# A change to a kernel

A Trainium2 kernel in Tile. Each change is traced through the code before it is run; then its result is given, and at the end why.

## The inputs

From the reference program:

~~~python
D_MODEL = 1024
BATCH = 1
SEQ = 256
DEPTH = 1
N_MIXERS = 3
N_LAYERS_A = len(range(0, DEPTH, N_MIXERS))
N_LAYERS_B = len(range(1, DEPTH, N_MIXERS))
N_LAYERS_C = len(range(2, DEPTH, N_MIXERS))
DEEPNORM_ALPHA = (2.0 * DEPTH) ** 0.25
DEEPNORM_BETA = (8.0 * DEPTH) ** -0.25
LN_EPS = 1e-5
A_HEADS = 8
A_HEAD_DIM = D_MODEL // A_HEADS
MOBA_BLOCK = 256
MOBA_TOPK = 3
MOBA_Q_CHUNK = 16
REL_BUCKETS = 32
REL_MAX_DIST = 128
B_GROUPS = 8
B_WIDTH = 2 * D_MODEL
B_CHUNK = 128
C_HEADS = 4
C_KEY_DIM = D_MODEL // 2
C_VAL_DIM = D_MODEL
C_DK = C_KEY_DIM // C_HEADS
C_DV = C_VAL_DIM // C_HEADS
C_GATE_RANK = 16
C_GATE_NORMALIZER = 16.0
C_CHUNK = 64
C_IN_WIDTH = 2 * C_KEY_DIM + 2 * C_VAL_DIM + C_GATE_RANK
N_EXPERTS = 32
TOP_K = 4
D_EXPERT = D_MODEL
SWIGLU_LIMIT = 7.0
SWIGLU_ALPHA = 1.702
MOE_ROW_BLOCK = 128
MIX_WIDTH = D_MODEL
HGRN_WIDTH = MIX_WIDTH // 2
HGRN_HEADS = 4
HGRN_HEAD_DIM = HGRN_WIDTH // HGRN_HEADS
CONV_WIDTH = MIX_WIDTH - HGRN_WIDTH
CONV_K = 3
def setup_inputs(seed=0):
    out = dict(first_inputs(seed))
    for name, value in second_inputs(seed + 1).items():
        if name != "x":
            out[name + "_2"] = value
    return out
def setup_inputs(seed=0):
    import zlib
    import numpy as np
    out = dict(_drawn_inputs(seed))
    spreads = {}
    factors = {'moe_b_gate_up': 8.0, 'moe_b_down': 7.851, 'hgrn_norm_g_2': 2.713}
    for name, (base, spread) in spreads.items():
        noise = np.random.default_rng([zlib.crc32(name.encode()), seed]).standard_normal(out[name].shape)
        drawn = base * np.exp(spread * noise) if base else spread * noise
        out[name] = __import__('jax').numpy.asarray(drawn.astype(out[name].dtype))
    for name, factor in factors.items():
        out[name] = (out[name] * factor).astype(out[name].dtype)
    return out
~~~

## The kernel

This version passes the check below. Parts that the changes do not touch are left out, as marked.

~~~python
import math
from contextlib import ExitStack
import numpy as np
import concourse.bass as bass
import concourse.tile as tile
from concourse import mybir
from concourse._compat import with_exitstack
F32 = mybir.dt.float32
F32R = mybir.dt.float32r
I32 = mybir.dt.int32
U32 = mybir.dt.uint32
U8 = mybir.dt.uint8
# ... lines 13 to 16 left out
PSUM = bass.MemoryType.PSUM
DRAM = bass.MemoryType.DRAM
P = 128
D = 1024
T = 256
NT = T // P
KT = D // P
NH = 8
NE = 32
TOPK = 4
FF = 1024
CAP = 64
NB = 2
# ... lines 30 to 69 left out
def block_kernel(ctx: ExitStack, tc: tile.TileContext, a: dict, out: bass.AP, dbg=None):
# ... lines 71 to 76 left out
    const = ctx.enter_context(tc.tile_pool(name="const", bufs=1))
    wa = ctx.enter_context(tc.tile_pool(name="wa", bufs=SLOTS_A))
    pools = {}
    dram = ctx.enter_context(tc.tile_pool(name="dram", bufs=1, space=DRAM))
# ... lines 81 to 88 left out
    def load_rows(t, w, r0, n):
        cols = w.shape[1]
# ... lines 91 to 113 left out
    for e in range(NE + 1):
        gu = [(("gu", e, c), load_rows, (w_gu[e], c * 256, 2)) for c in range(4) if e < NE]
        dn = [(("dn", e - 1, c), load_rows, (w_dn[e - 1], c * 512, 4)) for c in range(2) if e > 0]
        loads += dn + gu if e == OVF_AT else gu + dn
# ... lines 118 to 128 left out
    tiles = {}
# ... lines 130 to 150 left out
    hpool = mid.enter_context(tc.tile_pool(name="hpool", bufs=1))
    h1 = hpool.tile([P, NT, D], F32, name="h1")
    G = hpool.tile([P, NT, NE], F32, name="G")
    sel = hpool.tile([P, NT, NE], F32, name="sel")
    R = hpool.tile([P, NT, NE], F32, name="R")
# ... lines 156 to 158 left out
    oh4 = [hpool.tile([P, TOPK, NE], F32, name=f"oh4{tt}") for tt in range(NT)]
# ... lines 160 to 163 left out
    for tt in range(NT):
# ... lines 165 to 173 left out
    wr = const.tile([P, KT, NE], F32, name="wr")
    br = const.tile([1, NE], F32, name="br")
    bgu = const.tile([96, 2 * FF], BF16, name="bgu")
    selb = const.tile([96, NE], BF16, name="selb")
# ... lines 178 to 184 left out
    R_LNG, R_LNB, R_PMIX, R_PFFN, R_NMIX, R_NFFN = (0, 1), (2, 3), 4, 5, 6, 7
# ... lines 186 to 211 left out
    with ExitStack() as c1:
        p1 = c1.enter_context(tc.tile_pool(name="p1", bufs=1))
        ps = c1.enter_context(tc.tile_pool(name="ps1", bufs=1, space=PSUM))
# ... lines 215 to 268 left out
        for tt in range(NT):
            for g in range(2):
                pt = ps.tile([P, 4, P], F32, name="xtp", tag="v", bufs=2)
                for j in range(4):
                    kt = 4 * g + j
                    nc.tensor.transpose(pt[:, j, :], xtok[:, tt, kt * P:(kt + 1) * P], ident)
                dh = xTh[:, 4 * g:4 * g + 4, tt * P:(tt + 1) * P]
                nc.scalar.copy(dh, pt)
                V.tensor_sub(xTl[:, 4 * g:4 * g + 4, tt * P:(tt + 1) * P], pt, f32(dh))
        def turn_bias():
            for g in range(NH // 2):
                pb = ps.tile([P, 512], F32, name="pbr", tag="qk", bufs=2)
                hs = slice(2 * g, 2 * g + 2)
                mm(pb, rev, brev[:, hs, :].rearrange("p h c -> p (h c)"), start=True, stop=True)
                V.tensor_copy(bias[:, hs, :].rearrange("p h c -> p (h c)"), pb)
# ... lines 284 to 290 left out
        def split(pool, piece, shape, tag=None):
            if tag:
                both = pool.tile([P, 2] + shape, F32R, name="hilo", tag=tag)
                hi, lo = both[:, 0], both[:, 1]
            else:
                hi = pool.tile([P] + shape, F32R, name="hi", tag="hi", bufs=3)
                lo = pool.tile([P] + shape, F32R, name="lo", tag="lo", bufs=3)
# ... lines 298 to 314 left out
        def attend(h, qT, kT):
            hl = h % 4
            S = ps.tile([P, 512], F32, name="S", tag="s")
            mm(S[:, 0:256], qT[:, hl, P:T], kT[:, hl, :], start=True, stop=True)
            mm(S[:, 256:384], qT[:, hl, 0:P], kT[:, hl, 0:P], start=True, stop=True)
# ... lines 320 to 333 left out
            pt = ps.tile([P, 512], F32, name="pT", tag="pt")
            nc.tensor.transpose(pt[:, 0:P], L[:, 256:384], ident)
            nc.tensor.transpose(pt[:, P:2 * P], L[:, 0:P], ident)
            nc.tensor.transpose(pt[:, 2 * P:3 * P], L[:, P:2 * P], ident)
            nc.scalar.copy(pT, pt[:, 0:384])
            o = ps.tile([P, 512], F32, name="oT", tag="o")
            sl = slice(hl * P, (hl + 1) * P)
# ... lines 341 to 344 left out
        for g in range(2):
            qkT = []
            for s in range(2):
                w = weight(("qkv", s, g), 2 if g == s == 0 else 5)
                w = w.rearrange("p (k c) -> p k c", c=512)
                for m in range(4):
                    pq = ps.tile([P, T], F32, name="pq", tag="qk", bufs=2)
                    proj_ch(p1, w, m, xTh, xTl, pq)
                    if m == 0:
                        qkT.append(p1.tile([P, 4, T], F32, name="qkT", tag="qkT", bufs=2))
                    nc.scalar.copy(qkT[s][:, m, :], pq)
# ... lines 356 to 359 left out
            pv = [ps.tile([P, 512], F32, name=f"pv{i}", tag="v", bufs=2) for i in range(NT)]
            proj_tok(p1, w, xTh, xTl, pv)
            for tt in range(NT):
                V.tensor_copy(vt[:, tt, :], pv[tt])
# ... lines 364 to 366 left out
        in_order.enter_context(tc.manual_schedule(engines={ET.SP}))
        lnr = []
        for k in range(4):
            pr = ps.tile([P, 512], F32, name="lnr", tag=("m", "s", "pt", "o")[k])
            bcast_row(pr, (R_LNG, R_LNB)[k // 2][0], k % 2)
            lnr.append(pr)
        wo = [weight(("ao", g), 0).rearrange("p (k c) -> p k c", c=D) for g in range(2)]
        pump(first_moe + 4)
        acc = [[ps.tile([P, 512], F32, name=f"ao{tt}{j}", tag=("v", "qk")[tt], bufs=2)
# ... lines 376 to 378 left out
        def out_proj(kt, hi, lo, tt, h, first, last):
            sl = slice(tt * P, (tt + 1) * P)
            mm3(acc[tt][h], oTh[:, kt, sl], oTl[:, kt, sl], hi[:, halves(h)], lo[:, halves(h)],
                first, last)
        def stats(tt):
            st = p1.tile([P, 2, 6], F32, name="lnst", tag="lnst", bufs=2)
            mv = p1.tile([P, 4], F32, name="lnmv", tag="lnmv", bufs=2)
            for h in range(2):
                u = h1[:, tt, halves(h)]
                V.scalar_tensor_tensor(u, xtok[:, tt, halves(h)], ALPHA, acc[tt][h],
# ... lines 389 to 412 left out
        def turn(tt, hT, g):
            pt = ps.tile([P, 4, P], F32, name="htp", tag="v", bufs=2)
            for j in range(4):
                kt = 4 * g + j
                nc.tensor.transpose(pt[:, j, :], h1[:, tt, kt * P:(kt + 1) * P], ident)
            nc.scalar.copy(hT[:, 4 * g:4 * g + 4, :], pt)
        def logits(hT):
            lg = ps.tile([P, NE], F32, name="lg", tag="qk", bufs=2)
# ... lines 421 to 424 left out
        def choose(tt, lg):
            lgs = p1.tile([P, NE], F32, name="lgs", tag="lgs", bufs=2)
# ... lines 427 to 434 left out
            V.tensor_tensor(oh4[tt], iota[:, None, 0:NE].to_broadcast([P, TOPK, NE]),
                            tf[:, 0:TOPK, None].to_broadcast([P, TOPK, NE]), op=OP.is_equal)
# ... lines 437 to 443 left out
        rest = {}
        for kt in range(SHARED, KT):
            rest[kt] = split(p1, wo[kt // 4][:, kt % 4, :], [D], {3: "xTh", 4: "xTl"}.get(kt))
        for h in range(2):
            for kt in range(SHARED, KT):
                out_proj(kt, *rest[kt], 0, h, False, kt == KT - 1)
        for h in range(2):
            for kt in reversed(range(SHARED, KT)):
                out_proj(kt, *rest[kt], 1, h, False, kt == SHARED)
        in_order.enter_context(tc.manual_schedule(engines={ET.PE, ET.DVE, ET.Activation}))
        s0, s1 = stats(0), stats(1)
        next(s0), next(s0), next(s0)
        n0 = scaled(0, next(s0))
        next(n0), next(n0), next(s1), next(s1), next(s1)
        hT = [p1.tile([P, KT, P], F32, name="hT", tag="qkT", bufs=2) for _ in range(NT)]
        turn(0, hT[0], 0)
        turn(0, hT[0], 1)
        n1 = scaled(1, next(s1))
        lg0 = logits(hT[0])
        next(n1)
        turn(1, hT[1], 0)
        next(n1)
        turn(1, hT[1], 1)
        lg1 = logits(hT[1])
        choose(0, lg0)
        pp = ps.tile([P, NT, NE], F32, name="pp", tag="m")
        mm(pp[:, 0, :], tri, sel[:, 0, :], start=True, stop=True)
        V.scalar_tensor_tensor(R[:, 0, :], pp[:, 0, :], 1.0, sel[:, 0, :], op0=OP.add, op1=OP.mult)
        choose(1, lg1)
        mm(pp[:, 1, :], ones, sel[:, 0, :], start=True, stop=False)
        mm(pp[:, 1, :], tri, sel[:, 1, :], start=False, stop=True)
# ... lines 475 to 494 stand in the diff
            V.tensor_scalar(cnt, cnt, float(CAP), float(NE), op0=OP.is_gt, op1=OP.mult)
            V.tensor_copy(cnti, cnt)
            for tt in range(NT):
                nm = p2.tile([P, 2], F32, name="nm", tag="nm", bufs=2)
                V.tensor_scalar(nm[:, 0:1], top[tt][:, 0:1], -1.0, None, op0=OP.mult)
                g4 = p2.tile([P, TOPK], F32, name="g4", tag="g4", bufs=2)
                act(g4, top[tt][:, 0:TOPK], AF.Exp, bias=nm[:, 0:1], scale=1.0,
                    accum_out=nm[:, 1:2])
                V.reciprocal(nm[:, 1:2], nm[:, 1:2])
                V.tensor_scalar(g4, g4, nm[:, 1:2], None, op0=OP.mult)
                V.tensor_tensor(oh4[tt], oh4[tt], g4[:, :, None].to_broadcast([P, TOPK, NE]),
                                op=OP.mult)
                V.tensor_reduce(G[:, tt, :], oh4[tt].rearrange("p k e -> p e k"), axis=AX.X,
                                op=OP.add)
        def forget_bounds():
            V.tensor_sub(lb, prm[:, 0, 20:24], prm[:, 0, 20:24])
            act(lb, lb, AF.Exp)
            sm = p2.tile([P, 4], F32, name="sm", tag="g4", bufs=2)
            V.reciprocal(sm, lb)
            V.tensor_mul(sm, sm, lb)
            V.tensor_sub(lb, sm, sm)
# ... lines 516 to 529 stand in the diff
        batches = {}
        AHEAD = SLOTS_A + len(IN_B) - 1
        def make_batch(b):
            oh = p2.tile([P, NT, NB, CAP], F32, name="oh", tag="oh", bufs=2)
            es = slice(b * NB, (b + 1) * NB)
            for tt in range(NT):
                V.tensor_tensor(oh[:, tt], iota[:, None, 1:CAP + 1].to_broadcast([P, NB, CAP]),
# ... lines 537 to 543 stand in the diff
                        mm(pg[:, j, :], h1[:, tt, kt * P:(kt + 1) * P],
                           oh[:, tt].rearrange("p e s -> p (e s)"),
                           start=(tt == 0), stop=(tt == NT - 1))
                (nc.scalar.copy if kk else V.tensor_copy)(xs[:, 4 * kk:4 * kk + 4, :], pg)
            batches[b] = [xs, oh]
        def weigh_batch(b):
            xs, oh = batches[b]
            wt = p2.tile([P, NT, NB, CAP], F32, name="wt", tag="wt")
            es = slice(b * NB, (b + 1) * NB)
# ... lines 553 to 559 stand in the diff
            wT = p2.tile([P, T], F32, name="wT", tag="wT", bufs=2)
            V.tensor_copy(wT, pw)
            batches[b] = [xs, wT]
        def swiglu(dst, pg, pu):
            gt = p2.tile([P, 512], F32, name="sw_g", tag="sw_g")
            V.tensor_scalar(gt, pg, LIMIT, None, op0=OP.min)
            act(dst, gt, AF.Sigmoid, scale=SW_ALPHA)
            V.tensor_mul(gt, gt, dst)
            V.tensor_scalar(dst, pu, LIMIT, -LIMIT, op0=OP.min, op1=OP.max)
            V.scalar_tensor_tensor(dst, dst, 1.0, gt, op0=OP.add, op1=OP.mult)
# ... lines 570 to 577 stand in the diff
                    c0 = q * FF + h * 512
                    mm(dst[h * CAP:(h + 1) * CAP, :], sel_e, bgu[:, c0:c0 + 512],
                       start=True, stop=False)
            for c in range(4):
                w = weight(("gu", e, c), AHEAD).rearrange("p (k c) -> p k c", c=2 * FF)
                for k in range(2):
                    kt = 2 * c + k
                    for q, dst in ((0, pg), (1, pu)):
                        for h in range(2):
                            c0 = q * FF + h * 512
                            mm(dst[h * CAP:(h + 1) * CAP, :], xs[:, kt, col:col + CAP],
                               w[:, k, c0:c0 + 512], start=False, stop=(kt == KT - 1))
            at = p2.tile([P, 512], F32, name="at", tag="act")
# ... lines 591 to 597 stand in the diff
            nc.any.tensor_copy(aT, pt)
# ... lines 599 to 605 stand in the diff
                    lhs = aT[:, k, c * CAP:(c + 1) * CAP]
                    for h in range(2):
                        mm(pd[h * CAP:(h + 1) * CAP, :], lhs, w[:, k, h * 512:(h + 1) * 512],
                           start=(c == 0 and k == 0), stop=(c == 1 and k == 3))
            if e % 2 == 0:
                ys_pair[e // 2] = p2.tile([P, 2, 512], F32, name="ys", tag="ys")
            ys = ys_pair[e // 2]
            o = (e % 2) * CAP
            for h in range(2):
                (nc.scalar.copy if h else V.tensor_copy)(
                    ys[o:o + CAP, h, :], pd[h * CAP:(h + 1) * CAP, :])
        def combine(lhs, ys, last=False):
# ... lines 618 to 624 stand in the diff
                        V.bn_stats(st2[:, tt, h, :], y[:, tt, cs])
        def overflow():
            n = nc.values_load(cnti[0:1, 0:1], min_val=0, max_val=NE)
            with tc.If(n > 0), tc.For_i(0, n, 1) as e:
                for g in range(2):
                    s0 = CAP + g * P
                    oh = p2.tile([P, NT, P], F32, name="ooh", tag="oh", bufs=2)
                    wt = p2.tile([P, NT, P], F32, name="owt", tag="wt")
                    for tt in range(NT):
                        V.tensor_scalar(oh[:, tt], iota, R[:, tt, bass.ds(e, 1)], float(-s0 - 1),
                                        op0=OP.subtract, op1=OP.is_equal)
                        V.tensor_scalar(wt[:, tt], oh[:, tt], G[:, tt, bass.ds(e, 1)], None,
# ... lines 637 to 655 stand in the diff
                    sel_e = col.to_broadcast([96, P])
                    for q in range(2):
                        for h in range(2):
                            c0 = q * FF + h * 512
                            mm(acc[q][h], sel_e, bgu[:, c0:c0 + 512], start=True, stop=False)
                    for kt in range(KT):
                        for q in range(2):
                            w = p2.tile([P, FF], F32, name="ow", tag="ys")
                            nc.sync.dma_start(
                                w, w_gu[bass.ds(e, 1), kt * P:(kt + 1) * P, q * FF:(q + 1) * FF]
                                .rearrange("o p c -> p (o c)"))
                            for h in range(2):
                                mm(acc[q][h], xs[:, kt, :], w[:, h * 512:(h + 1) * 512],
                                   start=False, stop=(kt == KT - 1))
                    aT = []
                    for h in range(2):
# ... lines 672 to 678 stand in the diff
                        nc.sync.dma_start(w, w_dn[bass.ds(e, 1), kt * P:(kt + 1) * P, :]
                                          .rearrange("o p c -> p (o c)"))
                        for h in range(2):
                            mm(pd[h], aT[kt // 4][:, kt % 4, :], w[:, h * 512:(h + 1) * 512],
                               start=(kt == 0), stop=(kt == KT - 1))
                    ys = xs_tile("oys", [2, 512])
                    for h in range(2):
                        V.tensor_copy(ys[:, h, :], pd[h])
                    combine(wT, ys)
        prev = None
        def finish(e, aT):
            down(e, aT)
            if e % 2 == 1:
                combine(batches.pop(e // NB)[1], ys_pair.pop(e // 2), e == NE - 1)
        make_batch(0)
        in_order.close()
        gates()
        forget_bounds()
        weigh_batch(0)
        for e in range(NE):
            if e == OVF_AT:
                finish(*prev)
                prev = None
                pump(order[("gu", e, 0)] + AHEAD + 1)
                overflow()
                tc.no_sync_barrier()
                make_batch(e // NB)
                weigh_batch(e // NB)
            at = gate_up(e)
            if e == 0:
                start_y()
            if e % NB == NB - 1 and e + 1 < NE and e + 1 != OVF_AT:
                make_batch(e // NB + 1)
                weigh_batch(e // NB + 1)
            if prev is not None:
                finish(*prev)
            prev = (e, transpose_act(at))
        finish(*prev)
    if "y" in dbg:
        nc.sync.dma_start(dbg["y"].rearrange("(n p) d -> p n d", p=P), y)
    mid.close()
    with ExitStack() as c3:
        p3 = c3.enter_context(tc.tile_pool(name="p3", bufs=1, reuse_waits="tile"))
        def pcol(i):
            return prm[:, 0, i:i + 1]
        def fconv(j, tile_):
            if j == 0:
                return prm[:, 0, 40 + tile_:41 + tile_]
            c = (j - 1) * 44 + tile_
            return prm[:, 1, c:c + 1]
        x1 = y
        def split(piece, shape, on_pool=False):
            hi = p3.tile([P] + shape, F32R, name="hi", tag="hi", bufs=3)
            lo = p3.tile([P] + shape, F32R, name="lo", tag="lo", bufs=3)
            nc.scalar.copy(hi, piece)
            (nc.gpsimd if on_pool else V).tensor_sub(lo, piece, f32(hi))
            return hi, lo
        def rms_scale(src_list):
            ss = p3.tile([P, 4], F32, name="ss", tag="ss", bufs=2)
            for i, s in enumerate(src_list):
                junk = p3.tile([P, s.shape[-1]], F32, name="junk", tag="tmpA", bufs=2)
                act(junk, s, AF.Square, accum_out=ss[:, i:i + 1])
            if len(src_list) == 2:
                V.tensor_add(ss[:, 0:1], ss[:, 0:1], ss[:, 1:2])
# ... lines 743 to 749 stand in the diff
                junk = p3.tile([P, 512], F32, name="junk", tag="tmpA", bufs=2)
                act(junk, u[h], AF.Square, accum_out=ss[:, h:h + 1])
                if h == 0:
                    yield
            V.tensor_add(ss[:, 0:1], ss[:, 0:1], ss[:, 1:2])
            act(ss[:, 2:3], ss[:, 0:1], AF.Sqrt, bias=eps_rms, scale=1.0 / D)
            yield
            V.reciprocal(ss[:, 3:4], ss[:, 2:3])
            pts = []
            for h in range(2):
# ... lines 760 to 766 stand in the diff
                yield
            for h in range(2):
                dst = (slice(None), slice(4 * h, 4 * h + 4), slice(tt * P, (tt + 1) * P))
# ... lines 770 to 784 stand in the diff
        def add_normed(psums, tt, pg, dst_fn):
            rs = rms_scale(psums)
            for h in range(2):
                cs = slice(h * 512, (h + 1) * 512)
                tm = p3.tile([P, 512], F32, name="anm", tag="tmpB", bufs=2)
                nc.scalar.mul(tm, psums[h], rs)
# ... lines 791 to 809 stand in the diff
                    parts.append(split(wv[:, 2 * kk:2 * kk + 2, :], [2, 512], True))
                    return
                hi = pm.tile([P, 2, 512], F32R, name="hi3", tag="cx")
                lo = pm.tile([P, 2, 512], F32R, name="lo3", tag="cy")
                nc.scalar.copy(hi, wv[:, 2 * kk:2 * kk + 2, :])
                nc.gpsimd.tensor_sub(lo, wv[:, 2 * kk:2 * kk + 2, :], f32(hi))
                parts.append((hi, lo))
            def proj_v(tt):
                sl = slice(tt * P, (tt + 1) * P)
                for kt in range(KT):
                    hi, lo = parts[kt // 2]
                    mm3(pv[tt], hh[:, kt, sl], hl[:, kt, sl], hi[:, kt % 2, :], lo[:, kt % 2, :],
                        kt == 0, kt == KT - 1)
            def norm2(tt):
                mv = p3.tile([P, 4], F32, name="mv2", tag="mv", bufs=2)
                V.bn_aggr(mv[:, 0:2], st2[:, tt].rearrange("p a b -> p (a b)"))
                act(mv[:, 2:3], mv[:, 1:2], AF.Sqrt, bias=eps_ln, scale=1.0)
                yield
                V.reciprocal(mv[:, 2:3], mv[:, 2:3])
                V.scalar_tensor_tensor(mv[:, 3:4], mv[:, 0:1], -1.0, mv[:, 2:3],
                                       op0=OP.mult, op1=OP.mult)
                u = [x1[:, tt, h * 512:(h + 1) * 512] for h in range(2)]
                act(u[1], u[1], AF.Identity, bias=mv[:, 3:4], scale=mv[:, 2:3])
                V.tensor_scalar(u[0], u[0], mv[:, 0:1], mv[:, 2:3],
                                op0=OP.subtract, op1=OP.mult)
                yield
                for h in range(2):
                    V.tensor_mul(u[h], u[h], lnr[h])
                    V.tensor_add(u[h], u[h], lnr[2 + h])
                    yield
            in_order = tc.manual_schedule(engines={ET.PE, ET.DVE, ET.Activation})
            with in_order:
# ... lines 842 to 848 stand in the diff
                next(m1)
                proj_v(0)
                next(m1), next(m1), next(m1)
                proj_v(1)
            for tt in range(NT):
                nc.any.tensor_copy(vt[:, tt, :], pv[tt])
            if "h2" in dbg:
                nc.sync.dma_start(dbg["h2"].rearrange("(n p) d -> p n d", p=P), x1)
            QP = pm.tile([P, 4, T], F32, name="QP")
            KS = pm.tile([P, 4, T], F32, name="KS")
            TA = pm.tile([P, 4 * T], F32, name="TA")
            TB = pm.tile([P, 2 * T], F32, name="TB")
            PD = pm.tile([P, 3, 4, P], F32, name="PD")
            gs = pm.tile([P, 4, T], F32, name="gs")
            cx = pm.tile([P, 4, T], F32, name="cx")
            cy = pm.tile([P, 4, T], F32, name="cy")
            def sig(src, scale=1.0):
                s = p3.tile([P, T], F32, name="sg", tag="sg", bufs=3)
                act(s, src, AF.Sigmoid, scale=scale)
                return s
            def evac(c, m, pq):
                if c == 1:
                    s = sig(pq)
                    V.tensor_scalar(TA[:, m * T:(m + 1) * T], s, oml[:, m:m + 1], lb[:, m:m + 1],
                                    op0=OP.mult, op1=OP.add)
                    s = sig(pq, -1.0)
                    V.tensor_scalar(KS[:, m, :], s, oml[:, m:m + 1], None, op0=OP.mult)
                elif c == 0:
                    s = sig(pq)
                    V.scalar_tensor_tensor(QP[:, m, :], pq, P ** -0.5, s, op0=OP.mult, op1=OP.mult)
                elif c == 3:
                    s = sig(pq)
                    V.scalar_tensor_tensor(gs[:, m, :], pq, pcol(16 + m), s, op0=OP.mult, op1=OP.mult)
                elif c == 5:
                    nc.scalar.copy(cx[:, m, :], pq)
                elif c == 6:
                    V.tensor_mul(cx[:, m, :], cx[:, m, :], pq)
                    act(cy[:, m, :], cx[:, m, :], AF.Identity, bias=0.0, scale=pcol(24 + 8 + m))
                    V.scalar_tensor_tensor(cy[:, m, 1:T], cx[:, m, 0:T - 1], pcol(24 + 4 + m),
                                           cy[:, m, 1:T], op0=OP.mult, op1=OP.add)
                    V.scalar_tensor_tensor(cy[:, m, 2:T], cx[:, m, 0:T - 2], pcol(24 + m),
                                           cy[:, m, 2:T], op0=OP.mult, op1=OP.add)
                elif c == 4:
                    V.tensor_mul(cy[:, m, :], cy[:, m, :], pq)
            wtile = {}
            def unit(c, m):
                if m == 0:
# ... lines 896 to 902 stand in the diff
                evac(c, m, pq)
            for c in (1, 0):
                for m in range(4):
                    unit(c, m)
            rest = [(c, m) for c in (3, 5, 6, 4) for m in range(4)]
            def some_units(n):
                for _ in range(n):
                    if rest:
# ... lines 911 to 923 stand in the diff
                    if lv < 0:
                        V.tensor_tensor(PD[:, 2 * tt], px,
                                        ident[:, None, :].to_broadcast([P, 4, P]), op=OP.mult)
                    else:
                        V.copy_predicated(PD[:, 2 * tt],
                                          masks[:, lv, None, :].to_broadcast([P, 4, P]), px)
            scores(-1)
            V.tensor_mul(QP.rearrange("p h t -> p (h t)"), QP.rearrange("p h t -> p (h t)"), TA)
            tot, other = TA, TB
            for lv in range(8):
                scores(lv)
                some_units(1)
                if lv == 7:
                    break
                H = 1 << lv
                nb = 4 * T // (2 * H)
                tv = tot[:, 0:2 * nb].rearrange("p (b two) -> p b two", two=2)
                qv = QP.rearrange("p h t -> p (h t)").rearrange("p (b two s) -> p b two s", two=2, s=H)
                kv = KS.rearrange("p h t -> p (h t)").rearrange("p (b two s) -> p b two s", two=2, s=H)
                V.tensor_tensor(qv[:, :, 1, :], qv[:, :, 1, :],
                                tv[:, :, 0:1].to_broadcast([P, nb, H]), op=OP.mult)
                V.tensor_tensor(kv[:, :, 0, :], kv[:, :, 0, :],
                                tv[:, :, 1:2].to_broadcast([P, nb, H]), op=OP.mult)
                V.tensor_tensor(other[:, 0:nb], tv[:, :, 0], tv[:, :, 1], op=OP.mult)
# ... lines 948 to 954 stand in the diff
                    mm(po[:, j, :], vt[:, 0, sl], PD[:, 0:2, h, :], start=True, stop=False)
                    mm(po[:, j, P:T], vt[:, 1, sl], PD[:, 2, h, :], start=False, stop=True)
# ... lines 957 to 970 stand in the diff
                src = mx[:, kt, :] if kt < 4 else cy[:, kt - 4, :]
                nc.scalar.copy(mh[:, kt, :], src)
                V.tensor_sub(ml[:, kt, :], src, f32(mh[:, kt, :]))
            if "mix" in dbg:
# ... lines 975 to 981 stand in the diff
                    sl = slice(tt * P, (tt + 1) * P)
                    for h in range(2):
                        cs = slice(h * 512, (h + 1) * 512)
                        mm3(acc[h], mh[:, kt, sl], ml[:, kt, sl], hi[:, cs], lo[:, cs],
                            kt == 0, kt == KT - 1)
# ... lines 987 to 1004 stand in the diff
                    for kt in range(KT):
                        mm3(pu[:, g, :], hi[:, kt, :], lo[:, kt, :], hh[:, kt, :], hl[:, kt, :],
                            kt == 0, kt == KT - 1)
                cv = []
                for g in range(2):
                    ch = g * NFB + j
                    c = pf.tile([P, T], F32, name=f"cv{g}", tag=f"cv{g}", bufs=2)
                    act(c, pu[:, g, :], AF.Identity, bias=0.0, scale=fconv(2, ch))
                    V.scalar_tensor_tensor(c[:, 1:T], pu[:, g, 0:T - 1], fconv(1, ch), c[:, 1:T],
                                           op0=OP.mult, op1=OP.add)
                    V.scalar_tensor_tensor(c[:, 2:T], pu[:, g, 0:T - 2], fconv(0, ch), c[:, 2:T],
                                           op0=OP.mult, op1=OP.add)
                    cv.append(c)
                s = p3.tile([P, T], F32, name="fsg", tag="sg", bufs=3)
                act(s, cv[0], AF.Sigmoid)
                V.tensor_mul(s, s, cv[0])
                V.tensor_mul(s, s, cv[1])
                ah = pf.tile([P, T], F32R, name="ah", tag="ah", bufs=3)
                al = pf.tile([P, T], F32R, name="al", tag="al", bufs=3)
                nc.scalar.copy(ah, s)
                V.tensor_sub(al, s, f32(ah))
                return ah, al
            def fdown(j, ah, al):
                if j % 4 == 0:
                    wd[0] = weight(("fd", j // 4)).rearrange("p (k c) -> p k c", c=D)
                hi, lo = split(wd[0][:, j % 4, :], [D])
                for tt in range(NT):
                    sl = slice(tt * P, (tt + 1) * P)
                    for h in range(2):
                        cs = slice(h * 512, (h + 1) * 512)
                        mm3(acc[tt][h], ah[:, sl], al[:, sl], hi[:, cs], lo[:, cs],
                            j == 0, j == NFB - 1)
            prev = None
            for j in range(NFB):
                cur = (j, *up(j))
                if prev is not None:
# ... lines 1041 to 1047 stand in the diff
                nc.sync.dma_start(out[0, tt * P:(tt + 1) * P, :], ot)
_INS = ["x", "rel_bias", "a_w_in", "a_w_out", "ln_g", "ln_b", "moe_w_router", "moe_b_router",
        "moe_w_gate_up", "moe_b_gate_up", "moe_w_down", "moe_b_down", "lb_param_2", "w_in_2",
        "w_out_2", "conv_w_2", "ffn_w_up_2", "ffn_conv_w_2", "ffn_w_down_2", "hgrn_norm_g_2",
        "pre_mix_g_2", "post_mix_g_2", "pre_ffn_g_2", "post_ffn_g_2"]
def kernel(**inputs):
    import concourse.bacc as _bacc
    from concourse.bass_utils import run_bass_kernel_spmd as _run
    nc = _bacc.Bacc("TRN2", target_bir_lowering=False, num_devices=1)
    arrays, args = {}, {}
    given = {n: np.ascontiguousarray(inputs[n]) for n in _INS}
    given.update(shape_constants())
    for name, arr in given.items():
        arrays[f"in_{name}_dram"] = arr
        args[name] = nc.dram_tensor(f"in_{name}_dram", arr.shape, mybir.dt.from_np(arr.dtype),
                                    kind="ExternalInput").ap()
    out = nc.dram_tensor("out_0_dram", (1, T, D), F32, kind="ExternalOutput").ap()
    with tile.TileContext(nc) as tc:
        block_kernel(tc, args, out)
    r = _run(nc, [arrays], core_ids=[0])
    return r.results[0]["out_0_dram"]
~~~

## The check

Each version is built for the chip and then run in the instruction-level simulator with its race detector on. The run must end, and the outputs must be finite and agree with the reference within bounds. A version can fail by a data race, a semaphore race, a deadlock, NaN or inf, wrong values, a read of memory that it has not written, or a refusal by the build. The simulator fills memory that was never written with NaN and refuses most reads of bytes that still belong to an earlier tile. Tile gives a tile its slot at its first write; tiles of one tag take their slots in the order in which the code first writes them, while other ready work may be reordered; a deadlock over slots is found when the kernel is built.

## Change 1, to the kernel above

~~~diff
--- before.py
+++ after.py
@@ -475,20 +475,20 @@
         V.scalar_tensor_tensor(R[:, 1, :], pp[:, 1, :], 1.0, sel[:, 1, :], op0=OP.add, op1=OP.mult)
     if "h1" in dbg:
         nc.sync.dma_start(dbg["h1"].rearrange("(n p) d -> p n d", p=P), h1)
+    psum = ctx.enter_context(tc.tile_pool(name="ps2", bufs=2, space=PSUM, reuse_waits="tile"))
+    def bank(name, shape, tag):
+        return psum.tile(shape, F32, name=name, tag=tag)
     y = xtok
     with ExitStack() as c2:
         pools["b"] = c2.enter_context(tc.tile_pool(name="wb", bufs=1, reuse_waits="tile"))
         pump(first_moe + SLOTS_A + len(IN_B))
         p2 = c2.enter_context(tc.tile_pool(name="p2", bufs=1, reuse_waits="tile"))
-        psw = c2.enter_context(tc.tile_pool(name="psw", bufs=1, space=PSUM, reuse_waits="tile"))
-        pst = c2.enter_context(tc.tile_pool(name="pst", bufs=1, space=PSUM, reuse_waits="tile"))
-        ps = c2.enter_context(tc.tile_pool(name="ps2", bufs=1, space=PSUM, reuse_waits="tile"))
         def xs_tile(n, shape):
             return p2.tile([P] + shape, F32, name=n, tag="xs")
         bdn = p2.tile([NE, D], F32, name="bdn", tag="ys")
         nc.gpsimd.dma_start(bdn, a["moe_b_down"][0])
         def gates():
-            pc = pst.tile([P, NE], F32, name="pcnt", tag="t")
+            pc = bank("pcnt", [P, NE], "t")
             mm(pc, ones, sel[:, 0, :], start=True, stop=False)
             mm(pc, ones, sel[:, 1, :], start=False, stop=True)
             V.tensor_reduce(cnt, pc, axis=AX.X, op=OP.max)
@@ -516,14 +516,14 @@
             V.tensor_scalar(oml, lb, -1.0, 1.0, op0=OP.mult, op1=OP.add)
         def start_y():
             GT = p2.tile([NE, T], F32, name="GT", tag="wt")
-            gp = pst.tile([P, 512], F32, name="gp", tag="t")
+            gp = bank("gp", [P, 512], "t")
             for tt in range(NT):
                 nc.tensor.transpose(gp[0:NE, tt * P:(tt + 1) * P], G[:, tt, :], ident)
             V.tensor_copy(GT, gp[0:NE, 0:T])
             for tt in range(NT):
                 for h in range(2):
                     cs = slice(h * 512, (h + 1) * 512)
-                    pb = ps.tile([P, 512], F32, name="pb", tag="m", bufs=2)
+                    pb = bank("pb", [P, 512], "m")
                     mm(pb, GT[:, tt * P:(tt + 1) * P], bdn[:, cs], start=True, stop=True)
                     V.scalar_tensor_tensor(y[:, tt, cs], h1[:, tt, cs], ALPHA, pb,
                                            op0=OP.mult, op1=OP.add)
@@ -537,7 +537,7 @@
                                 R[:, tt, es, None].to_broadcast([P, NB, CAP]), op=OP.is_equal)
             xs = xs_tile("xs", [KT, NB * CAP])
             for kk in range(KT // 4):
-                pg = ps.tile([P, 4, NB * CAP], F32, name="pgat", tag="m", bufs=2)
+                pg = bank("pgat", [P, 4, NB * CAP], "m")
                 for j in range(4):
                     kt = 4 * kk + j
                     for tt in range(NT):
@@ -553,7 +553,7 @@
             for tt in range(NT):
                 V.tensor_tensor(wt[:, tt], oh[:, tt],
                                 G[:, tt, es, None].to_broadcast([P, NB, CAP]), op=OP.mult)
-            pw = pst.tile([P, T], F32, name="pw", tag="t")
+            pw = bank("pw", [P, T], "t")
             for tt in range(NT):
                 nc.tensor.transpose(pw[:, tt * P:(tt + 1) * P],
                                     wt[:, tt].rearrange("p e s -> p (e s)"), ident)
@@ -570,8 +570,8 @@
         def gate_up(e):
             xs, _ = batches[e // NB]
             col = (e % NB) * CAP
-            pg = psw.tile([P, 512], F32, name="pg", tag="g", bufs=2)
-            pu = psw.tile([P, 512], F32, name="pu", tag="u", bufs=2)
+            pg = bank("pg", [P, 512], "g")
+            pu = bank("pu", [P, 512], "u")
             sel_e = selb[:, e:e + 1].to_broadcast([96, CAP])
             for q, dst in ((0, pg), (1, pu)):
                 for h in range(2):
@@ -591,7 +591,7 @@
             swiglu(at, pg, pu)
             return at
         def transpose_act(at, tag="aT"):
-            pt = pst.tile([P, 4, P], F32, name="atp", tag="t")
+            pt = bank("atp", [P, 4, P], "t")
             for j in range(4):
                 nc.tensor.transpose(pt[:, j, :], at[:, j * P:(j + 1) * P], ident)
             aT = p2.tile([P, 4, P], F32, name="aT", tag=tag)
@@ -599,7 +599,7 @@
             return aT
         ys_pair = {}
         def down(e, aT):
-            pd = pst.tile([P, 512], F32, name="pd", tag="d")
+            pd = bank("pd", [P, 512], "t")
             for c in range(2):
                 w = weight(("dn", e, c), AHEAD).rearrange("p (k c) -> p k c", c=D)
                 for k in range(4):
@@ -618,7 +618,7 @@
             for tt in range(NT):
                 for h in range(2):
                     cs = slice(h * 512, (h + 1) * 512)
-                    pc = ps.tile([P, 512], F32, name="pc", tag="m", bufs=2)
+                    pc = bank("pc", [P, 512], "m")
                     mm(pc, lhs[:, tt * P:(tt + 1) * P], ys[:, h, :], start=True, stop=True)
                     V.tensor_add(y[:, tt, cs], y[:, tt, cs], pc)
                     if last:
@@ -637,19 +637,19 @@
                                         op0=OP.mult)
                     xs = xs_tile("oxs", [KT, P])
                     for kk in range(KT // 4):
-                        pg = ps.tile([P, 4, P], F32, name="opgat", tag="m", bufs=2)
+                        pg = bank("opgat", [P, 4, P], "m")
                         for j in range(4):
                             kt = 4 * kk + j
                             for tt in range(NT):
                                 mm(pg[:, j, :], h1[:, tt, kt * P:(kt + 1) * P], oh[:, tt],
                                    start=(tt == 0), stop=(tt == NT - 1))
                         V.tensor_copy(xs[:, 4 * kk:4 * kk + 4, :], pg)
-                    pw = pst.tile([P, T], F32, name="opw", tag="t")
+                    pw = bank("opw", [P, T], "t")
                     for tt in range(NT):
                         nc.tensor.transpose(pw[:, tt * P:(tt + 1) * P], wt[:, tt], ident)
                     wT = p2.tile([P, T], F32, name="owT", tag="wT", bufs=2)
                     V.tensor_copy(wT, pw)
-                    acc = [[psw.tile([P, 512], F32, name=f"oa{q}{h}", tag="gu"[q], bufs=2)
+                    acc = [[bank(f"oa{q}{h}", [P, 512], "gu"[q])
                             for h in range(2)] for q in range(2)]
                     col = p2.tile([96, 1], BF16, name="ocol", tag="lgs", bufs=2)
                     V.tensor_copy(col, selb[:, bass.ds(e, 1)])
@@ -672,7 +672,7 @@
                         at = p2.tile([P, 512], F32, name="oat", tag="act")
                         swiglu(at, acc[0][h], acc[1][h])
                         aT.append(transpose_act(at, ("aT", "sw_g")[h]))
-                    pd = [(pst, ps)[h].tile([P, 512], F32, name=f"opd{h}", tag="dm"[h], bufs=1 + h)
+                    pd = [bank(f"opd{h}", [P, 512], "tm"[h])
                           for h in range(2)]
                     for kt in range(KT):
                         w = p2.tile([P, D], F32, name="owd", tag="ys")
@@ -743,7 +743,7 @@
             act(ss[:, 2:3], ss[:, 0:1], AF.Sqrt, bias=eps_rms, scale=1.0 / D)
             V.reciprocal(ss[:, 3:4], ss[:, 2:3])
             return ss[:, 3:4]
-        def pre_norm(tt, ps, tag, grow, hh, hl):
+        def pre_norm(tt, grow, hh, hl):
             ss = p3.tile([P, 4], F32, name="pss", tag="pss", bufs=2)
             u = [x1[:, tt, h * 512:(h + 1) * 512] for h in range(2)]
             for h in range(2):
@@ -760,7 +760,7 @@
                 xn = p3.tile([P, 512], F32, name="xn", tag="tmpB", bufs=2)
                 V.scalar_tensor_tensor(xn, u[h], ss[:, 3:4], grow[:, h, :],
                                        op0=OP.mult, op1=OP.mult)
-                pt = ps.tile([P, 4, P], F32, name="ntp", tag=tag, bufs=2)
+                pt = bank("ntp", [P, 4, P], "t")
                 for j in range(4):
                     nc.tensor.transpose(pt[:, j, :], xn[:, j * P:(j + 1) * P], ident)
                 pts.append(pt)
@@ -770,15 +770,15 @@
                 nc.scalar.copy(hh[dst], pts[h])
                 V.tensor_sub(hl[dst], pts[h], f32(hh[dst]))
             yield
-        def row_in_sbuf(row, ps, ptag, pool, tag):
+        def row_in_sbuf(row, ptag, pool, tag):
             r = pool.tile([P, 2, 512], F32, name="row", tag=tag)
             for h in range(2):
-                pr = ps.tile([P, 512], F32, name="rowp", tag=ptag, bufs=2)
+                pr = bank("rowp", [P, 512], ptag)
                 bcast_row(pr, row, h)
                 nc.scalar.copy(r[:, h, :], pr)
             return r
-        def row_on_all(row, ps, tag):
-            pg = [ps.tile([P, 512], F32, name=f"pgn{h}", tag=tag, bufs=2) for h in range(2)]
+        def row_on_all(row, tag):
+            pg = [bank(f"pgn{h}", [P, 512], tag) for h in range(2)]
             for h in range(2):
                 bcast_row(pg[h], row, h)
             return pg
@@ -791,19 +791,18 @@
                 V.tensor_mul(tm, tm, pg[h])
                 V.tensor_add(dst_fn(h), x1[:, tt, cs], tm)
         with ExitStack() as c4:
-            ps = c4.enter_context(tc.tile_pool(name="ps3", bufs=1, space=PSUM, reuse_waits="tile"))
             pm = c4.enter_context(tc.tile_pool(name="pm", bufs=1, reuse_waits="tile"))
+            grow = row_in_sbuf(R_NMIX, "g", pm, "gs")
             lnr = []
             for k in range(4):
-                pr = ps.tile([P, 512], F32, name="lnr2", tag=("pq", "v")[k // 2], bufs=2)
+                pr = bank("lnr2", [P, 512], ("g", "u")[k // 2])
                 bcast_row(pr, (R_LNG, R_LNB)[k // 2][1], k % 2)
                 lnr.append(pr)
-            grow = row_in_sbuf(R_NMIX, ps, "tp", pm, "gs")
             hh = p3.tile([P, KT, T], F32R, name="hh", tag="hh")
             hl = p3.tile([P, KT, T], F32R, name="hl", tag="hl")
             vt = pm.tile([P, NT, HW], F32, name="vt2")
             wv = weight(("w2", 2)).rearrange("p (k c) -> p k c", c=512)
-            pv = [ps.tile([P, 512], F32, name=f"pv{i}", tag="x", bufs=2) for i in range(NT)]
+            pv = [bank(f"pv{i}", [P, 512], "m") for i in range(NT)]
             parts = []
             def split_v(kk):
                 if kk < 3:
@@ -842,7 +841,7 @@
                 for kk in range(3):
                     split_v(kk)
                 n0, n1 = norm2(0), norm2(1)
-                m0, m1 = (pre_norm(tt, ps, "tp", grow, hh, hl) for tt in range(NT))
+                m0, m1 = (pre_norm(tt, grow, hh, hl) for tt in range(NT))
                 next(n0), next(n0), next(n0), next(m0), next(n0), next(n1), next(m0), next(n1)
                 next(m0), next(m0), next(n1), next(m0), next(m1), next(n1)
                 split_v(3)
@@ -896,7 +895,7 @@
                     wtile[c] = weight(("w2", c)).rearrange("p (k c) -> p k c", c=512)
                 w = wtile[c]
                 hi, lo = split(w[:, :, m * P:(m + 1) * P], [KT, P], m % 2 == 1)
-                pq = ps.tile([P, T], F32, name="pq2", tag="pq", bufs=2)
+                pq = bank("pq2", [P, T], "g")
                 for kt in range(KT):
                     mm3(pq, hi[:, kt, :], lo[:, kt, :], hh[:, kt, :], hl[:, kt, :],
                         kt == 0, kt == KT - 1)
@@ -911,13 +910,13 @@
                         unit(*rest.pop(0))
             def scores(lv):
                 if lv == 7:
-                    px = ps.tile([P, 4, P], F32, name="px", tag="x", bufs=2)
+                    px = bank("px", [P, 4, P], "m")
                     for h in range(4):
                         mm(px[:, h, :], KS[:, h, 0:P], QP[:, h, P:T], start=True, stop=True)
                     V.tensor_copy(PD[:, 1], px)
                     return
                 for tt in range(NT):
-                    px = ps.tile([P, 4, P], F32, name="px", tag="x", bufs=2)
+                    px = bank("px", [P, 4, P], "m")
                     sl = slice(tt * P, (tt + 1) * P)
                     for h in range(4):
                         mm(px[:, h, :], KS[:, h, sl], QP[:, h, sl], start=True, stop=True)
@@ -948,7 +947,7 @@
                 tot, other = other, tot
             mx = KS
             for hp in range(2):
-                po = ps.tile([P, 2, T], F32, name="po", tag="x", bufs=2)
+                po = bank("po", [P, 2, T], "m")
                 for j in range(2):
                     h = 2 * hp + j
                     sl = slice(h * P, (h + 1) * P)
@@ -957,14 +956,14 @@
                 some_units(1)
                 sq = p3.tile([P, 2, T], F32, name="sq", tag="tmpB", bufs=2)
                 act(sq, po, AF.Square)
-                pn = ps.tile([P, 2, T], F32, name="pn", tag="tp", bufs=2)
+                pn = bank("pn", [P, 2, T], "t")
                 mm(pn, ones, sq, start=True, stop=True)
                 act(sq, pn, AF.Sqrt, bias=eps_rms, scale=1.0 / P)
                 V.reciprocal(sq, sq)
                 V.tensor_mul(sq, sq, po)
                 V.tensor_mul(mx[:, 2 * hp:2 * hp + 2, :], sq, gs[:, 2 * hp:2 * hp + 2, :])
             some_units(len(rest))
-            pg = row_on_all(R_PMIX, ps, "x")
+            pg = row_on_all(R_PMIX, "m")
             mh = p3.tile([P, KT, T], F32R, name="mh", tag="hh")
             ml = p3.tile([P, KT, T], F32R, name="ml", tag="hl")
             for kt in range(KT):
@@ -975,7 +974,7 @@
                 nc.sync.dma_start(dbg["mix"].rearrange("(k p) t -> p k t", p=P), f32(mh))
             wo = [weight(("o2", g)).rearrange("p (k c) -> p k c", c=D) for g in range(2)]
             for tt in range(NT):
-                acc = [ps.tile([P, 512], F32, name=f"mo{tt}{j}", tag=("pq", "v")[tt], bufs=2)
+                acc = [bank(f"mo{tt}{j}", [P, 512], ("g", "u")[tt])
                        for j in range(2)]
                 for kt in range(KT):
                     hi, lo = split(wo[kt // 4][:, kt % 4, :], [D], kt % 3 == 2)
@@ -987,18 +986,17 @@
                 add_normed(acc, tt, pg, lambda h: x1[:, tt, h * 512:(h + 1) * 512])
             hh = p3.tile([P, KT, T], F32R, name="hh2", tag="hh")
             hl = p3.tile([P, KT, T], F32R, name="hl2", tag="hl")
-            grow = row_in_sbuf(R_NFFN, ps, "tp", pm, "cx")
-            for step in zip(*[pre_norm(tt, ps, "tp", grow, hh, hl) for tt in range(NT)]):
+            grow = row_in_sbuf(R_NFFN, "t", pm, "cx")
+            for step in zip(*[pre_norm(tt, grow, hh, hl) for tt in range(NT)]):
                 pass
         with ExitStack() as c5:
-            ps = c5.enter_context(tc.tile_pool(name="ps4", bufs=1, space=PSUM, reuse_waits="tile"))
             pf = c5.enter_context(tc.tile_pool(name="pf", bufs=1, reuse_waits="tile"))
-            acc = [[ps.tile([P, 512], F32, name=f"fa{i}{j}") for j in range(2)] for i in range(NT)]
+            acc = [[bank(f"fa{i}{j}", [P, 512], "gu"[i]) for j in range(2)] for i in range(NT)]
             wu, wd = {}, {}
             def up(j):
                 if j % 2 == 0:
                     wu[0] = weight(("up", j // 2)).rearrange("p (g k c) -> p g k c", g=2, c=256)
-                pu = ps.tile([P, 2, T], F32, name="pu4", tag="u", bufs=2)
+                pu = bank("pu4", [P, 2, T], "m")
                 for g in range(2):
                     o = (j % 2) * P
                     hi, lo = split(wu[0][:, g, :, o:o + P], [KT, P])
@@ -1041,7 +1039,7 @@
                     fdown(*prev)
                 prev = cur
             fdown(*prev)
-            pg = row_on_all(R_PFFN, ps, "g")
+            pg = row_on_all(R_PFFN, "t")
             for tt in range(NT):
                 ot = pf.tile([P, D], F32, name="ot", tag="ot", bufs=2)
                 add_normed(acc[tt], tt, pg, lambda h: ot[:, h * 512:(h + 1) * 512])
~~~

### Trace

1. Hunks in order.
- 475: opens one PSUM pool `ps2` on `ctx` with `bufs=2` and a helper `bank`; removes `psw`, `pst`, `ps`; `pcnt` moves to tag "t".
- 516 to 672: `gp`, `pw`, `atp`, `opw` go to "t"; `pb`, `pgat`, `pc`, `opgat` to "m"; `pg`/`pu` and `oa` to "g"/"u"; `pd` moves from "d" to "t"; `opd` takes "t" and "m".
- 743, 770: `pre_norm`, `row_in_sbuf` and `row_on_all` lose the pool argument; `ntp` uses "t".
- 791: `ps3` is removed; `grow` is built before `lnr` and on "g"; `lnr` is on "g","u"; `pv` on "m".
- 842 to 987: "pq" becomes "g", "v" becomes "u", "x" becomes "m", "tp" becomes "t".
- 987, 1041: `ps4` is removed; `fa` uses "g","u", `pu4` "m", the last `pgn` "t".

2. Space. Four tags, "t", "m", "g", "u", with two slots each make 8 slots. The largest shapes are `[P, 512]`, `[P, 4, P]` and `[P, 2, T]`, all 512 fp32 or 2 KiB, one bank. The Trainium skill's PSUM page gives 8 banks of 2 KiB per partition, so 8 of 8 are used. Is another PSUM pool alive? `ps1` is in `c1`, and the new line stands at the indentation after that `with`; `ps3` and `ps4` are gone. The total fits exactly.

3. Names. After `c1`, `ps` would name a closed pool, so does a stale use remain? In the MoE phase every allocation now calls `bank`. In `c4`, `lnr2`, `pv`, `pq2`, both `px`, `po`, `pn`, `mo` do, and in `c5` `fa` and `pu4`. Call arguments: `row_in_sbuf(R_NMIX, "g", pm, "gs")` and `row_in_sbuf(R_NFFN, "t", pm, "cx")` match `(row, ptag, pool, tag)`; `row_on_all(R_PMIX, "m")` and `row_on_all(R_PFFN, "t")` match `(row, tag)`; both `pre_norm` calls match four parameters. The lines left out of the listing from 475 on stand in the diff. No stale name is visible.

4. Pool lifetime. `ps2` is entered on `ctx` while `mid` is open, and `mid.close()` comes before `ctx` ends. Could that break a nesting rule? `mid` visibly holds `hpool`, which is SBUF, while `ps2` is PSUM; closing `hpool` leaves no hole in PSUM. No printed line shows a nesting check across spaces. A small unknown stays here.

5. Tag "t" in the expert loop, two slots. Is more than two ever needed at once?
- Start: `make_batch(0)` uses "m"; `gates` takes `pcnt`, read by `V.tensor_reduce(cnt, pc, ...)`; `weigh_batch(0)` takes `pw`, freed by `V.tensor_copy(wT, pw)`.
- e=0: `gp` is freed by `V.tensor_copy(GT, gp[0:NE, 0:T])`; then `atp(0)` is freed by `nc.any.tensor_copy(aT, pt)`.
- e=1: `pw(1)`, then `pd(0)`, freed by the two copies into `ys`, then `atp(1)`.
- Middle, e=9: `pw(5)`, `pd(8)`, `atp(9)`.
- End: `pd(30)`, `atp(31)`, `pd(31)`.
Each is consumed before the next is begun in code order, so one live tile suffices and the second slot gives overlap.

6. Can the merge of "d" into "t" close a cycle through another tag? `pd(e-1)` must now come before `atp(e)` and after any `pw` written earlier in code. `pd(0)` needs `aT(0)`, from `atp(0)`, already earlier. `pw(1)` needs `wT`, which has two slots; at e=2b+1 the calls to `finish` have reached expert 2b-1, so `combine` of batch b-1 has released the older one. `ys`, one slot, needs the earlier pair's `combine`, which uses "m" only. The second `dn` chunk needs a weight slot, for most experts freed by gate-up matmuls that use "g" and "u", and for expert 4 by the matmuls of `pd(3)`, an earlier "t" tile. No edge points from an earlier use to a later "t" tile, so this closes.

7. Overflow. Per g, "t" takes `opw`, two `atp`, `opd0`; "m" takes two `opgat`, `opd1`, four `pc`. `acc` needs two of "g" and two of "u" at once, which is the full count; the preceding `finish(*prev)` consumed the last ordinary pair. During `mm(pd[h], ...)` `opd0` and `opd1` live together in different tags, the two `atp` having been copied already. Both are evacuated by `V.tensor_copy(ys[:, h, :], pd[h])` before `combine` asks for "m". Per iteration the counts are 8 "t", 14 "m", 4 "g" and 4 "u"; each of these tiles is written and last read inside the body, so no extra live tile is carried over the back edge.

8. Start of `c4`. `grow` writes two "g" tiles, each freed by `nc.scalar.copy(r[:, h, :], pr)`, before `lnr` claims both "g" and both "u". Had `lnr` come first, `grow` on "g" would wait for `norm2`, which the in-order section runs later; the move avoids this. The early write of `pm` tag "gs" reads only the row source and the PSUM bank, and the later `gs = pm.tile(...)` still follows the last read of `grow`.

9. In-order section. `lnr` holds g2 and u2, `pv` m2, `ntp` t2. For `m0`, the two `ntp` are read by `nc.scalar.copy(hh[dst], pts[h])` and the `V.tensor_sub`. The printed `next` sequence advances `m0` four times before `m1` first advances, and the remaining steps of `m0` and `m1` lie around lines that follow. Is `m1` asking for "t" before `m0` lets go? `pre_norm` yields after h=0, after the Sqrt, once after the transposes, and at the end. The four `next(m0)` calls reach that end, so all copies of `m0` are issued before the first `next(m1)`. Two slots suffice.

10. Rest of `c4`. `unit(1, 0)` takes "g" after `norm2` has finished with `lnr[0:2]`. The `px` tiles take "m" after `nc.any.tensor_copy(vt[:, tt, :], pv[tt])`. `po` is on "m", `pn` on "t", `pq2` on "g": separate tags for tiles live together. `pgn` takes both "m" slots after the last `po`, and holds them through `add_normed`; meanwhile `mo0` uses "g" and `mo1` "u", and `some_units(len(rest))` has already drained "g". For the second `pre_norm`, `rowp` and four `ntp` share two "t" slots. In the `zip`, the transposes for tt=1 are coded before the copies for tt=0. The manual section has ended there, so the copies for tt=0, whose inputs are ready, run and free the slots. This closes without an order inversion being forced.

11. `c5`. `fa00`, `fa01` fill "g", `fa10`, `fa11` fill "u", with `"gu"[i]`; they stay live over all j. `pu4` rotates on "m", first waiting for the old `pgn` readers in `add_normed`. The last `pgn` pair uses "t", free since the `ntp` copies. Nothing else asks for "g" or "u" there.

12. Values and hardware. Every accumulating tile has its own bank, so, by the PSUM page's `first_mm` rule, clearing bits in one bank cannot drop another tile's partial sums. `pd`'s halves write partitions 0-63 and 64-127, hence different quadrants. Each group still begins with `start=True`, and operands, shapes and engines are unchanged; no GpSimd line reads these tiles. Full-size readers of `px`, `po`, `pg` read regions that matmuls wrote in full.

13. Weighing. No fault was found. The riskiest new access is `pd` sharing "t" with `atp` and `pw`, closed by the evacuations in `nc.any.tensor_copy(aT, pt)`, `V.tensor_copy(wT, pw)` and the `ys` copies; next is `lnr` on "g", closed by `grow` standing first. The lifetime of `ps2` across `mid.close()` is the remaining small doubt. The forecast is a pass.

Verdict before the run: it passes the check (chance of passing: 90 in 100).

### Result

The version passed the check.

## Why change 1 passed

A near version deadlocked:

~~~text
DeadlockException: Deadlock detected!
Tile rowp_5146 (needed by I-5147, InstMatmult from kernel.py::189) is waiting for a slot of tag 'g' of pool 'ps2' (bufs=2); all of that tag's slots are held by lnr2_5133, lnr2_5136.
Tile hi_5310 (needed by I-5312, InstTensorCopy from kernel.py::733) is waiting for a slot of tag 'hi' (without tag= or offset=, a tile's tag is its name) of pool 'p3' (bufs=3); all of that tag's slots are held by hi_5161, hi_5165, hi_5169.
[cut]
~~~

From that version to this one:

~~~diff
--- before.py
+++ after.py
@@ -793,4 +793,5 @@
         with ExitStack() as c4:
             pm = c4.enter_context(tc.tile_pool(name="pm", bufs=1, reuse_waits="tile"))
+            grow = row_in_sbuf(R_NMIX, "g", pm, "gs")
             lnr = []
             for k in range(4):
@@ -798,5 +799,4 @@
                 bcast_row(pr, (R_LNG, R_LNB)[k // 2][1], k % 2)
                 lnr.append(pr)
-            grow = row_in_sbuf(R_NMIX, "g", pm, "gs")
             hh = p3.tile([P, KT, T], F32R, name="hh", tag="hh")
             hl = p3.tile([P, KT, T], F32R, name="hl", tag="hl")
~~~

The easiest break was tag "g" at the start of `c4`. `bank` gives it two slots, and both `grow` (its two `rowp` tiles) and `lnr[0:2]` need them.

In this version `grow = row_in_sbuf(R_NMIX, "g", pm, "gs")` stands first. Each `rowp` is drained by `nc.scalar.copy(r[:, h, :], pr)`, so both slots return before `lnr` claims them.

The near version differs only in placing that line after the `lnr` loop. Its message says `rowp_5146` waits for tag 'g', whose slots `lnr2_5133` and `lnr2_5136` hold.

The printed code closes the cycle. `norm2(1)` multiplies by `lnr[0]` in its third advance. In the manually ordered section the third advance of `m0`, which reads `grow[:, 0, :]`, comes before that. So `grow` waits for `lnr`, and the release of `lnr` waits for `grow`. The `hi_5310` wait is likely downstream: the three holders fit the `hi` tiles of `split_v`, which are released by `proj_v`.

In the kernel before the change `grow` used "tp" and `lnr` used "pq" and "v", which kept them apart. The slot rule comes from the check's statement of Tile and the message.

On a chip. No chip run of this version is shown, and a pass in the simulator leaves that open.

The trace in hindsight. The forecast was right, and step 8 decided it by naming the move of `grow`. It left out half of the cycle, namely that `m0` reads `grow` before `norm2(1)` releases `lnr`.

Step 9 is false: "advances `m0` four times before `m1`" should be five, and "once after the transposes" should be twice, since that `yield` is inside the `h` loop. "The four `next(m0)` calls reach that end" fails too; the fifth issues the copies, still before `m1` starts, so its conclusion stands.

Step 10 says the tt=0 copies have inputs that "are ready"; only the h=0 copy does when the third `ntp` waits, and that copy with its `V.tensor_sub` frees the slot.

Step 7 is false where it says that `finish(*prev)` consumed the last ordinary pair: `swiglu`, called at the end of `gate_up`, is what reads `pg` and `pu`, and `finish` takes only `aT`. Its conclusion stands, since that `gate_up` also comes before `overflow()`. Step 1 says `pcnt` moves to tag "t", but it had that tag in `pst` already and changes only its pool.

Step 6 rested on the unprinted `weight` for slot release. The pass settles step 4's doubt about `ps2` outliving `mid`.

To carry over. When PSUM pools with separate tags are merged into a few two-slot tags, check in a manually ordered section that no long-lived tile holds a tag's slots while its release comes after a use of a tile still waiting for that tag. A short-lived tile drained before the holders are written avoids the cycle.
